# A change to a kernel

A Trainium2 kernel in Tile for eight cores. Each change is traced through the code before it is run; then its result is given, and at the end why.

## The inputs

From the reference program:

~~~python
D_MODEL = 1024
BATCH = 1
SEQ = 256
DEPTH = 2
GRID_W = 64
CTX_LEN = 256
D_FF = 2816
H_RET = 4
RET_DV = D_MODEL // H_RET
RET_DK = RET_DV // 2
RET_CHUNK = 128
H_DIFF = 8
DIFF_DV = D_MODEL // H_DIFF
DIFF_DH = DIFF_DV // 2
Q_BLOCK = 128
ROPE_BASE = 10000.0
RET_DECAY_EXP0 = 5.0
EPS = 1e-6
N_MOD = 9
SPLIT_SIZES = (H_RET * RET_DK, H_RET * RET_DK, H_RET * RET_DV, H_RET * RET_DV,
               H_DIFF * 2 * DIFF_DH, H_DIFF * 2 * DIFF_DH, H_DIFF * DIFF_DV, 2 * D_MODEL)
SPLIT_POINTS = tuple(int(v) for v in np.cumsum(SPLIT_SIZES)[:-1])
IN_WIDTH = int(sum(SPLIT_SIZES))
kernel_name = "hybrid_retention_diffattn_dit_block"
_drawn_inputs = setup_float32
def setup_float32(seed: int = 0) -> dict:
    key = jax.random.key(0)
    ks = jax.random.split(key, 15)
    f32 = jnp.float32
    nrm = lambda k, shape, s: s * jax.random.normal(k, shape, f32)
    decay0 = jnp.log(2.0 ** (RET_DECAY_EXP0 + jnp.arange(H_RET, dtype=f32)) - 1.0)
    return {
        "x": nrm(ks[0], (BATCH, SEQ, D_MODEL), 1.0),
        "c": nrm(ks[1], (BATCH, D_MODEL), 1.0),
        "ctx": nrm(ks[2], (BATCH, CTX_LEN, D_MODEL), 1.0),
        "c_ctx": nrm(ks[3], (D_MODEL,), 1.0),
        "w_ada": nrm(ks[4], (DEPTH, D_MODEL, N_MOD * D_MODEL), D_MODEL ** -0.5),
        "b_ada": nrm(ks[5], (DEPTH, N_MOD * D_MODEL), 0.02),
        "norm_w": 1.0 + nrm(ks[6], (DEPTH, 6, D_MODEL), 0.02),
        "ffn_w_in": nrm(ks[7], (DEPTH, 2, D_MODEL, 2 * D_FF), D_MODEL ** -0.5),
        "ffn_w_out": nrm(ks[8], (DEPTH, 2, D_FF, D_MODEL), D_FF ** -0.5),
        "w_in": nrm(ks[9], (DEPTH, D_MODEL, IN_WIDTH), D_MODEL ** -0.5),
        "w_out": nrm(ks[10], (DEPTH, D_MODEL, D_MODEL), D_MODEL ** -0.5),
        "ret_decay_logit": decay0[None, None, :] + nrm(ks[11], (DEPTH, 2, H_RET), 0.1),
        "ret_gn_w": 1.0 + nrm(ks[12], (DEPTH, H_RET * RET_DV), 0.02),
        "diff_lambda": nrm(ks[13], (DEPTH, 4, DIFF_DH), 0.1),
        "diff_subln_w": 1.0 + nrm(ks[14], (DEPTH, DIFF_DV), 0.02),
    }
def setup_float32(seed=0):
    import zlib
    import numpy as np
    out = dict(_drawn_inputs(seed))
    spreads = {}
    factors = {'ret_gn_w': 5.383, 'diff_lambda': 3.055, 'diff_subln_w': 4.861}
    for name, (base, spread) in spreads.items():
        noise = np.random.default_rng([zlib.crc32(name.encode()), seed]).standard_normal(out[name].shape)
        drawn = base * np.exp(spread * noise) if base else spread * noise
        out[name] = jnp.asarray(drawn.astype(out[name].dtype))
    for name, factor in factors.items():
        out[name] = (out[name] * factor).astype(out[name].dtype)
    return out
def setup_inputs():
    return {k: jnp.asarray(v).astype(jnp.bfloat16) for k, v in setup_float32(0).items()}
~~~

## The kernel

This version passes the check below. Parts that the changes do not touch are left out, as marked.

~~~python
import math
import numpy as np
import ml_dtypes
import concourse.bass as bass
from concourse import mybir
from concourse.kernels.custom_comms import mesh
BF = mybir.dt.bfloat16
F32 = mybir.dt.float32
I32 = mybir.dt.int32
ACT = mybir.ActivationFunctionType
OP = mybir.AluOpType
# ... lines 12 to 17 stand in the diff
DFF = 2816
FT = ((0, 128), (128, 128), (256, 96))
AX8 = ("core_a", "core_b", "hbm")
def input_shard_spec():
    return {
        "x": (None, AX8, None),
        "ctx": (None, AX8, None),
        "c": (None, AX8),
        "c_ctx": (AX8,),
        "w_ada": (None, AX8, None),
# ... lines 28 to 30 left out
NTAB = 512 + 1024
def _const_table():
    tab = np.zeros((128, NTAB), np.float64)
    t = np.arange(256)
    p = np.arange(128)
    ang = t[None, :] * (10000.0 ** (-(p % 64) / 64.0))[:, None]
    sgn = np.where(p < 64, 1.0, -1.0)[:, None]
    tab[:, 0:256] = np.cos(ang)
    tab[:, 256:512] = np.sin(ang) * sgn
    rc = (p // 32) % 2
    pos = np.where(rc[:, None] == 0, t[None, :] // 64, t[None, :] % 64)
    ang = pos * (10000.0 ** (-(p % 16) / 16.0))[:, None]
    tab[:, 512:768] = np.cos(ang) * 0.125
    tab[:, 768:1024] = np.cos(ang)
    tab[:, 1024:1280] = np.sin(ang) * 0.125
# ... lines 46 to 105 stand in the diff
            n = (9216 - lo) // 1024
            for i in range(n):
                a = lo + i * 1024
                load(t[:, a:a + 1024], ins["w_ada"][l][:, a:a + 1024])
            adas[l] = t
        def load_ffn_in(l, i):
            t = wp.tile([128, 8, 704], BF, tag=f"fi{(2 * l + i) % 3}", name=f"fi{l}{i}")
            src = ins["ffn_w_in"][l, i].rearrange("(k p) c -> p k c", p=128)
            for k in range(0, 8, 4):
                for h in range(2):
                    load(t[:, k:k + 4, h * 352:(h + 1) * 352],
                         src[:, k:k + 4, bass.ds(pid * 352 + h * DFF, 352)])
            wins[l, i] = t
        def load_ffn_out(l, i):
            t = wp.tile([128, 3, D], BF, tag=f"fo{(2 * l + i) % 3}", name=f"fo{l}{i}")
            src = ins["ffn_w_out"][l, i]
            load(t[:, 0:2, :], src[0:256, :].rearrange("(k p) c -> p k c", p=128))
            load(t[0:96, 2, :], src[256:352, :])
            wouts[l, i] = t
        hd = pid // 2
        odd = pid % 2
        def load_mix(l):
            t = wp.tile([128, 8, 1280], BF, tag="mw", name=f"mw{l}")
            src = ins["w_in"][l].rearrange("(k p) c -> p k c", p=128)
            offs = [hd * 128, hd * 128 + 512, pid * 128 + 3072, pid * 128 + 4096,
                    pid * 128 + 1024, None, pid * 128 + 5120, pid * 128 + 2048,
# ... lines 132 to 138 stand in the diff
            mixo[l] = o
        load_ffn_in(0, 0)
        load_ffn_out(0, 0)
        load_ada(0)
        dl = cp.tile([128, 2, 2], BF, name="dl")
        lamv = cp.tile([128, 2, 4, 64], BF, name="lamv")
        wg = cp.tile([128, 2, 2, 128], BF, name="wg")
        for l in range(2):
            load(dl[:, l, :], ins["ret_decay_logit"][l][:, bass.ds(hd, 1)]
                 .rearrange("a b -> b a").partition_broadcast(128))
            load(lamv[:, l, :, :], ins["diff_lambda"][l].unsqueeze(0).partition_broadcast(128))
            load(wg[:, l, 0, :], ins["ret_gn_w"][l:l + 1, bass.ds(pid * 128, 128)].partition_broadcast(128))
            load(wg[:, l, 1, :], ins["diff_subln_w"][l:l + 1, :].partition_broadcast(128))
        load(tab[:], tabd[:, :])
        load_mix(0)
        depth[0] = 2
        load_ffn_in(0, 1)
        load_ffn_out(0, 1)
        load_ada(1)
        load_ffn_in(1, 0)
        load_ffn_out(1, 0)
        load_mix(1)
        load_ffn_in(1, 1)
        load_ffn_out(1, 1)
# ... lines 163 to 173 stand in the diff
        S.activation(th0[:], ct_sb[:], ACT.Tanh, scale=0.5)
        sc = cp.tile([128, 2], F32, name="sc")
        V.scalar_tensor_tensor(sc[:], th0[:], 1.0, ct_sb[:], op0=OP.add, op1=OP.mult)
# ... lines 177 to 205 stand in the diff
            m = mod[l]
            V.scalar_tensor_tensor(tmp[:], m[:, (3 * b + 1) * 8:(3 * b + 2) * 8, :], 1.0,
# ... lines 208 to 220 stand in the diff
                Gt = ap.tile([128, 8, 32], BF, tag=f"coG{s}", name="co")
                S.copy(Gt[:], tmp[:, :, s].unsqueeze(2).broadcast_to([128, 8, 32]))
                coef["G", l, b, s] = Gt
# ... lines 224 to 235 stand in the diff
            for it in range(2):
                a = sp.tile(shape, F32, tag="nw_a" + tag, name="nw_a")
                V.tensor_mul(a[:], y[:], y[:])
                V.scalar_tensor_tensor(a[:], a[:], -0.5, m, op0=OP.mult, op1=OP.mult)
                if it == 0:
                    y2 = sp.tile(shape, F32, tag="nw_y" + tag, name="nw_y2")
                    V.scalar_tensor_tensor(y2[:], a[:], 1.5, y[:], op0=OP.add, op1=OP.mult)
                    y = y2
# ... lines 244 to 284 stand in the diff
                        PE.matmul(ps[:, c2, :], lhsT=wt(i, c), rhs=rhs(i),
                                  start=(i == 0), stop=(i == len(kt) - 1))
# ... lines 287 to 317 stand in the diff
                              start=(k == 0), stop=(k == 7))
            return ps
        def mix(l, s, hT, full):
            isx = s == 0
            w = mixw[l]
# ... lines 323 to 332 stand in the diff
                    S.copy(raw[:], ps[:])
                    t1 = mp.tile([128, 2, 256], BF, tag="t1", name="t1")
                    t2 = mp.tile([128, 2, 256], BF, tag="t2", name="t2")
                    if nm == "r":
                        V.tensor_mul(t1[:], raw[:], cosr.unsqueeze(1).broadcast_to([128, 2, 256]))
# ... lines 338 to 344 stand in the diff
                    V.tensor_add(o[:], t1[:], t2[:])
                elif nm == "d" and full:
                    S.mul(o[:, 0, :], ps[:, 0, :], 0.125)
                    S.copy(o[:, 1, :], ps[:, 1, :])
                else:
# ... lines 350 to 373 stand in the diff
            krT, kdT = qk["r"][:, n - 1, :], qk["d"][:, n - 1, :]
            kv[s] = (krT, kdT, vt)
            if not full:
                return None
            qrT, qdT = qk["r"][:, 0, :], qk["d"][:, 0, :]
            srcs = [kv[1] + (mcx[l],), kv[0] + (mxx[l],)] if isx else [kv[1] + (mxx[l],)]
# ... lines 380 to 449 stand in the diff
            V.tensor_copy(mT[:], pT[:])
# ... lines 451 to 453 left out
        def setup_mix():
            dlf = cp.tile([128, 4], F32, name="dlf")
            V.tensor_copy(dlf[:], dl[:].rearrange("p l d -> p (l d)"))
            dab = cp.tile([128, 4], F32, name="dab")
            V.tensor_scalar(dab[:], dlf[:], -1.0, None, op0=OP.mult)
            V.tensor_tensor(dab[:], dab[:], dlf[:], op=OP.max)
# ... lines 460 to 466 left out
            lsum = cp.tile([128, 4], F32, name="lsum")
            V.tensor_reduce(lsum[:], lprod[:].rearrange("p l a d -> p (l a) d"), axis=AX.X, op=OP.add)
            S.activation(lsum[:], lsum[:], ACT.Exp)
            nlam = cp.tile([128, 2], F32, name="nlam")
# ... lines 471 to 473 left out
            for l in range(2):
                V.tensor_scalar(nlam[:, l:l + 1], nlam[:, l:l + 1], -lam_init[l], None, op0=OP.add)
            wgs = cp.tile([128, 2, 2, 128], BF, name="wgs")
# ... lines 477 to 484 stand in the diff
            mxx, mcx, mk = {}, {}, {}
            for l in range(2):
                mxx[l] = cp.tile([128, 2, 256], BF, name=f"mxx{l}")
                mcx[l] = cp.tile([128, 2, 256], BF, name=f"mcx{l}")
            for i, (dst, sgn, off, cmp) in enumerate(((mxx, 1.0, 0.0, OP.is_ge), (mxx, -1.0, 0.0, OP.is_le),
                                                      (mcx, 1.0, 256.0, None), (mcx, -1.0, 256.0, None))):
                dd = qp.tile([128, 2, 256], F32, tag=f"src{i % 2}", name="dd")
                V.tensor_scalar(dd[:], dist[:], sgn, off, op0=OP.mult, op1=OP.max if cmp else OP.add)
                if cmp:
                    mk = mp.tile([128, 2, 256], BF, tag="raw", name="mk")
                    V.tensor_scalar(mk[:], dist[:], 0.0, None, op0=cmp)
                for l in range(2):
# ... lines 497 to 500 left out
                    if i % 2:
                        V.tensor_add(dst[l][:], dst[l][:], e[:])
            P_.update(lg=lg, nlam=nlam, wgs=wgs, mxx=mxx, mcx=mcx)
        ada(0, 0, 16, adaA)
        coef_ab(0, 0)
        hs = {s: pre(0, 0, s) for s in (1, 0)}
        for l in range(2):
            last = l == 1
            ys = {}
            ys[1] = ffn(l, 0, 1, hs[1])
            if l == 0:
                ada(0, 16, 72, adas[0])
                coef_g(0, 0)
                coef_ab(0, 1)
            ys[0] = ffn(l, 0, 0, hs[0])
            post(l, 0, 1, ys[1])
            hs[1] = pre(l, 1, 1)
            if l == 0:
                setup_mix()
                coef_g(0, 1)
                coef_ab(0, 2)
                coef_g(0, 2)
            post(l, 0, 0, ys[0])
            hs[0] = pre(l, 1, 0)
            ys[1] = mix(l, 1, hs[1], not last)
            ys[0] = mix(l, 0, hs[0], True)
            if l == 0:
                ada(1, 0, 72, adas[1])
            if not last:
                post(l, 1, 1, ys[1])
# ... lines 531 to 533 left out
            if not last:
                ys[1] = ffn(l, 1, 1, hs[1])
            ys[0] = ffn(l, 1, 0, hs[0])
            if l == 0:
                coef_ab(1, 0)
                coef_g(1, 0)
                coef_ab(1, 1)
                coef_g(1, 1, (0,))
                coef_ab(1, 2, (0,))
                coef_g(1, 2, (0,))
            if not last:
                post(l, 2, 1, ys[1])
                hs[1] = pre(l + 1, 0, 1)
            post(l, 2, 0, ys[0])
            if not last:
# ... lines 549 to 561 stand in the diff
~~~

## The check

Each version is built for the chip and then run in the instruction-level simulator with its race detector on. The run must end, and the outputs must be finite and agree with the reference within bounds. A version can fail by a data race, a semaphore race, a deadlock, NaN or inf, wrong values, a read of memory that it has not written, or a refusal by the build. The simulator fills memory that was never written with NaN and refuses most reads of bytes that still belong to an earlier tile. Tile gives a tile its slot at its first write; tiles of one tag take their slots in the order in which the code first writes them, while other ready work may be reordered; a deadlock over slots is found when the kernel is built.

## Change 1, to the kernel above

~~~diff
--- before.py
+++ after.py
@@ -12,6 +12,8 @@
 AX = mybir.AxisListType
 G8 = [list(range(8))]
 EPS = 1e-6
+RC2, RCA, RCB = 0.37551552, -3.3344152, 4.9974213
+MAGIC = float(0x5F3759DF)
 D = 1024
 NCT = 8
 T = 256
@@ -46,60 +48,226 @@
     tab[:, 1280:1536] = np.sin(ang)
     return tab.astype(ml_dtypes.bfloat16)
 def _ident_table():
-    tab = np.zeros((128, 384), np.float64)
+    tab = np.zeros((128, 576), np.float64)
     tab[:, 0:128] = np.eye(128)
-    tab[:, 128:256] = 1.0
+    tab[:, 128:256] = 1.0 / D
+    tab[:, 512:576] = 1.0
+    hi = float(np.float64(EPS).astype(ml_dtypes.bfloat16))
+    tab[0, 384:512], tab[1, 384:512] = hi, EPS - hi
     for m in range(128):
         first = (m // 16) % 2 == 0
         tab[m + 16 if first else m - 16, 256 + m] = -1.0 if first else 1.0
     return tab.astype(ml_dtypes.bfloat16)
+class _Eng:
+    def __init__(self, rec, real, name):
+        self._r, self._e, self._n = rec, real, name
+    def __getattr__(self, m):
+        f = getattr(self._e, m)
+        return lambda *a, **k: self._r.add(self._n, f, m, a, k)
+def _is_ap(x):
+    return hasattr(x, "tensor") and hasattr(x, "shape")
+def _n(x):
+    return int(np.prod(list(x.shape)[1:])) if len(x.shape) > 1 else 1
+def _psum(x):
+    return x.space == bass.MemoryType.PSUM
+def _region(a):
+    ps, pn = a.ap[0]
+    ps = max(ps, 1)
+    p0, off = divmod(a.offset, ps)
+    m = 1
+    for st, n in sorted(a.ap[1:]):
+        if st == 0 or n == 1:
+            continue
+        if m == (1 << st) - 1 or (st == 1 and m == 1):
+            m = (1 << (st * n)) - 1
+        else:
+            m = sum(m << (st * i) for i in range(n))
+    return p0, p0 + pn, m << off
+def _hit(a, b):
+    return a[0] < b[1] and b[0] < a[1] and (a[2] & b[2]) != 0
+class _Rec:
+    LAT = {"PE": 200, "DVE": 150, "ACT": 155, "POOL": 0, "SP": 0, "GP": 200}
+    def __init__(self):
+        self.ops, self.hist, self.slots, self.first = [], {}, {}, {}
+    def tile(self, pool, bufs, shape, dt, tag=None, name=None):
+        t = pool.tile(shape, dt, tag=tag or name, name=name)
+        key = (id(pool), tag or name)
+        seq = self.slots.setdefault(key, [])
+        nm = t[:].tensor.name
+        if len(seq) >= bufs:
+            self.first[nm] = seq[-bufs]
+        seq.append(nm)
+        return t
+    def add(self, eng, f, m, args, kw, reads=None, writes=None, dur=None, done=None, dma=0):
+        if reads is None:
+            out = kw.get("out", args[0] if args else None)
+            writes = [out] + ([kw["accum_out"]] if kw.get("accum_out") is not None else [])
+            rest = list(args[(0 if "out" in kw else 1):]) + [v for k, v in kw.items() if k not in ("out", "accum_out")]
+            reads = [a for a in rest if _is_ap(a)]
+        if dur is None:
+            dur = self.cost(eng, m, writes[0], reads, kw)
+        i = len(self.ops)
+        deps = set()
+        sp = eng == "SP"
+        regs = [(a.tensor.name, _region(a)) for a in reads], [(a.tensor.name, _region(a)) for a in writes]
+        for nm, r in regs[0]:
+            deps.update(j for j, w, q in self.hist.get(nm, ()) if w and _hit(r, q))
+        for nm, r in regs[1]:
+            h = self.hist.get(nm)
+            if nm in self.first:
+                deps.update(j for j, _, _ in self.hist.get(self.first[nm], ()))
+            deps.update(j for j, _, q in (h or ()) if _hit(r, q))
+        for nm, r in regs[0]:
+            self.hist.setdefault(nm, []).append((i, False, r))
+        for nm, r in regs[1]:
+            self.hist.setdefault(nm, []).append((i, True, r))
+        self.ops.append(dict(e=eng, f=f, m=m, a=args, k=kw, d=dur, done=done if done is not None else dur, deps=deps, dma=dma,
+                             w=writes[0].tensor.name))
+        return i
+    @staticmethod
+    def cost(eng, m, out, reads, kw):
+        n = _n(out)
+        if eng == "PE":
+            n = _n(kw["rhs"]) if "rhs" in kw else int(reads[0].shape[0])
+            return max(n, 32) / 1.95
+        n = max([n] + [_n(r) for r in reads])
+        if eng == "ACT":
+            return 51 + n / 1.2 + (0 if _psum(reads[0]) else 43) + (60 if kw.get("accum_out") is not None else 0)
+        if eng == "DVE":
+            sb = not any(_psum(r) for r in reads if _n(r) > 1) and not _psum(out)
+            two = sb and all(mybir.dt.size(r.dtype) == 2 for r in reads + [out] if _n(r) > 1)
+            if m in ("tensor_mul", "tensor_add", "tensor_sub", "tensor_tensor"):
+                n = n / 2 if two else n
+            elif m in ("tensor_scalar", "tensor_copy"):
+                n = n / 4 if two else (n / 2 if sb else n)
+            elif m == "reciprocal":
+                n = 8 * n
+            return 69 + n / 0.96
+        return 300
+    def emit(self):
+        ops = self.ops
+        n = len(ops)
+        succ = [[] for _ in range(n)]
+        for i, o in enumerate(ops):
+            for j in o["deps"]:
+                succ[j].append(i)
+        bl = [0.0] * n
+        for i in range(n - 1, -1, -1):
+            o = ops[i]
+            t = o["done"] + self.LAT[o["e"]]
+            bl[i] = max([t] + [bl[j] + t for j in succ[i]])
+        left = [len(o["deps"]) for o in ops]
+        fin = [0.0] * n
+        free = dict.fromkeys(self.LAT, 0.0)
+        dma = 0.0
+        sp_next = [i for i, o in enumerate(ops) if o["e"] == "SP"]
+        spp = 0
+        ready = {i for i in range(n) if left[i] == 0}
+        order = []
+        while ready:
+            best, bk = None, None
+            cand = []
+            for i in ready:
+                o = ops[i]
+                if o["e"] == "SP" and i != sp_next[spp]:
+                    continue
+                est = free[o["e"]]
+                for j in o["deps"]:
+                    p = ops[j]
+                    same = p["e"] == o["e"]
+                    lat = 0 if same and o["e"] == "PE" else self.LAT[p["e"]]
+                    if p["done"] == p["d"] and same and o["e"] in ("POOL", "SP"):
+                        lat = 0
+                    est = max(est, fin[j] + lat)
+                cand.append((est, i))
+            m = min(c[0] for c in cand)
+            est, i = max((c for c in cand if c[0] <= m + 30), key=lambda c: bl[c[1]])
+            o = ops[i]
+            if o["dma"]:
+                st = max(est + (400 if o["e"] == "POOL" else 1300), dma)
+                dma = st + o["dma"]
+                fin[i] = max(est + o["done"], dma + 700)
+                free[o["e"]] = est + o["d"]
+            else:
+                fin[i] = est + o["done"]
+                free[o["e"]] = est + o["d"]
+            if o["e"] == "SP":
+                spp += 1
+            o["t"] = est
+            order.append(i)
+            ready.discard(i)
+            for j in succ[i]:
+                left[j] -= 1
+                if left[j] == 0:
+                    ready.add(j)
+        assert len(order) == n
+        order.sort(key=lambda i: ops[i]["t"])
+        for i in order:
+            o = ops[i]
+            o["f"](*o["a"], **o["k"])
+        return max(fin)
 def kernel(tc, ins, outs):
     nc = tc.nc
     pid = nc.sync.partition_id()
-    V, S, PE, SP = nc.vector, nc.scalar, nc.tensor, nc.sync
+    R = _Rec()
+    V, S, PE = _Eng(R, nc.vector, "DVE"), _Eng(R, nc.scalar, "ACT"), _Eng(R, nc.tensor, "PE")
+    GP = _Eng(R, nc.gpsimd, "POOL")
     import contextlib
     with contextlib.ExitStack() as es:
-        wp = es.enter_context(tc.tile_pool(name="wp", bufs=1))
-        cp = es.enter_context(tc.tile_pool(name="cp", bufs=1))
-        ap = es.enter_context(tc.tile_pool(name="ap", bufs=2))
-        qp = es.enter_context(tc.tile_pool(name="qp", bufs=1))
-        mp = es.enter_context(tc.tile_pool(name="mp", bufs=2))
-        sp = es.enter_context(tc.tile_pool(name="sp", bufs=3))
-        psA = es.enter_context(tc.tile_pool(name="psA", bufs=3, space=bass.MemoryType.PSUM))
-        psY = es.enter_context(tc.tile_pool(name="psY", bufs=2, space=bass.MemoryType.PSUM))
-        psB = es.enter_context(tc.tile_pool(name="psB", bufs=2, space=bass.MemoryType.PSUM))
-        psS = es.enter_context(tc.tile_pool(name="psS", bufs=1, space=bass.MemoryType.PSUM))
-        def psum(pool, shape, dt=F32, tag="p"):
-            return pool.tile(shape, dt, tag=tag, name=tag)
+        BUFS = {"wp": 1, "cp": 1, "ap": 2, "qp": 1, "mp": 1, "sp": 1}
+        pools = {n: es.enter_context(tc.tile_pool(name=n, bufs=b)) for n, b in BUFS.items()}
+        PB = {0: 3, 1: 3, "S": 1, "M": 1}
+        pps = {n: es.enter_context(tc.tile_pool(name=f"ps{n}", bufs=b, space=bass.MemoryType.PSUM))
+               for n, b in PB.items()}
+        class _Pool:
+            def __init__(self, n):
+                self.n = n
+            def tile(self, shape, dt, tag=None, name=None):
+                return R.tile(pools[self.n], BUFS[self.n], shape, dt, tag=tag, name=name)
+        wp, cp, ap, qp, mp, sp = (_Pool(n) for n in ("wp", "cp", "ap", "qp", "mp", "sp"))
+        def psum(p, shape, dt=F32):
+            return R.tile(pps[p], PB[p], shape, dt, tag="p", name="p")
+        def nbytes(x):
+            return int(np.prod(list(x.shape))) * mybir.dt.size(x.dtype)
         idd = nc.inline_tensor(_ident_table(), name="identtab")
         tabd = nc.inline_tensor(_const_table(), name="consttab")
-        idt = cp.tile([128, 384], BF, name="idt")
+        idt = cp.tile([128, 576], BF, name="idt")
         tab = cp.tile([128, NTAB], BF, name="tab")
         xin = cp.tile([32, 2, D], BF, name="xin")
         cin = cp.tile([2, 128], BF, name="cin")
         adaA = wp.tile([128, 2048], BF, name="adaA")
         rows = cp.tile([96, 3, 128], BF, name="rows")
-        S.dma_start(out=adaA[:, 0:1024], in_=ins["w_ada"][0][:, 0:1024])
-        S.dma_start(out=cin[0:1, :], in_=ins["c"][:, :])
-        S.dma_start(out=cin[1:2, :], in_=ins["c_ctx"][:].unsqueeze(0))
-        S.dma_start(out=idt[:], in_=idd[:, :])
-        S.dma_start(out=adaA[:, 1024:2048], in_=ins["w_ada"][0][:, 1024:2048])
-        S.dma_start(out=xin[:, 1, :], in_=ins["ctx"][0])
-        S.dma_start(out=xin[:, 0, :], in_=ins["x"][0])
-        S.dma_start(out=rows[:, 0, :], in_=ins["norm_w"].rearrange("l n (c p) -> (l n c) p", p=128))
+        def early(out, in_):
+            R.add("SP", lambda: nc.scalar.dma_start(out=out, in_=in_), "dma", (), {}, reads=[], writes=[out],
+                  dur=60, done=1900, dma=max(100, nbytes(out) / 330))
+        early(adaA[:, 0:1024], ins["w_ada"][0][:, 0:1024])
+        early(cin[0:1, :], ins["c"][:, :])
+        early(cin[1:2, :], ins["c_ctx"][:].unsqueeze(0))
+        early(idt[:], idd[:, :])
+        early(adaA[:, 1024:2048], ins["w_ada"][0][:, 1024:2048])
+        early(xin[:, 1, :], ins["ctx"][0])
+        early(xin[:, 0, :], ins["x"][0])
+        early(rows[:, 0, :], ins["norm_w"].rearrange("l n (c p) -> (l n c) p", p=128))
         for l in range(2):
-            S.dma_start(out=rows[0:72, 1 + l, :], in_=ins["b_ada"][l].rearrange("(j p) -> j p", p=128))
-        ident, ones, rotm = idt[:, 0:128], idt[:, 128:256], idt[:, 256:384]
+            early(rows[0:72, 1 + l, :], ins["b_ada"][l].rearrange("(j p) -> j p", p=128))
+        ident, onesd, rotm = idt[:, 0:128], idt[:, 128:256], idt[:, 256:384]
+        epsr, one2 = idt[0:2, 384:512], idt[0:2, 512:544]
         adas, wins, wouts, mixw, mixo = {}, {}, {}, {}, {}
-        chain = []
+        chain, loads = [], []
         depth = [4]
-        def load(out, in_):
-            d = SP.dma_start(out=out, in_=in_)
-            if len(chain) >= depth[0]:
-                tc.add_manual_dep(d.ins, chain[-depth[0]].ins.name,
-                                  mybir.DependencyInfo(mybir.DependencyClass.Sync, mybir.DependencyReason.DATA),
-                                  reason="pace")
-            chain.append(d)
+        def load(out, in_, eff=1.0):
+            d = depth[0]
+            def go():
+                i = nc.sync.dma_start(out=out, in_=in_)
+                if len(chain) >= d:
+                    tc.add_manual_dep(i.ins, chain[-d].ins.name,
+                                      mybir.DependencyInfo(mybir.DependencyClass.Sync, mybir.DependencyReason.DATA),
+                                      reason="pace")
+                chain.append(i)
+            k = R.add("SP", go, "dma", (), {}, reads=[], writes=[out], dur=60, done=1900, dma=max(100, eff * nbytes(out) / 330))
+            if len(loads) >= d:
+                R.ops[k]["deps"].add(loads[-d])
+            loads.append(k)
         def load_ada(l):
             t = wp.tile([128, 9216], BF, tag="ada", name=f"ada{l}")
             lo = 2048 if l == 0 else 0
@@ -132,7 +300,7 @@
                     pid * 128 + 6144, pid * 128 + 7168]
             offs[5] = hd * 256 + (1 - odd) * 128 + 1024
             for j in [0, 1, 2, 3, 4, 5, 6, 7, 8, 9]:
-                load(t[:, :, j * 128:(j + 1) * 128], src[:, :, bass.ds(offs[j], 128)])
+                load(t[:, :, j * 128:(j + 1) * 128], src[:, :, bass.ds(offs[j], 128)], 2.0)
             mixw[l] = t
             o = wp.tile([128, D], BF, name=f"mo{l}")
             load(o[:], ins["w_out"][l])
@@ -163,11 +331,11 @@
         cosr, sinr = tab[:, 0:256], tab[:, 256:512]
         cosd = tab[:, 512:1024].rearrange("p (n t) -> p n t", n=2)
         sind = tab[:, 1024:1536].rearrange("p (n t) -> p n t", n=2)
-        def tr(pool, in_, pp, ff):
-            t = psum(pool, [ff, pp], BF)
+        def tr(in_, pp, ff):
+            t = psum("M", [ff, pp], BF)
             PE.transpose(t[:], in_, ident[0:pp, 0:pp])
             return t
-        cT = tr(psB, cin[:], 2, 128)
+        cT = tr(cin[:], 2, 128)
         ct_sb = cp.tile([128, 2], F32, name="ct_sb")
         V.tensor_copy(ct_sb[:], cT[:])
         th0 = cp.tile([128, 2], F32, name="th0")
@@ -177,29 +345,35 @@
         scb = cp.tile([128, 2], BF, name="scb")
         V.tensor_scalar(scb[:], sc[:], 0.5, None, op0=OP.mult)
         nwT = cp.tile([128, 2, 6, 8], F32, name="nwT")
-        pt = tr(psB, rows[0:96, 0, :], 96, 128)
+        pt = tr(rows[0:96, 0, :], 96, 128)
         V.tensor_copy(nwT[:].rearrange("p l n c -> p (l n c)"), pt[:])
         baT = cp.tile([128, 2, 72], F32, name="baT")
         for l in range(2):
-            pt = tr(psB, rows[0:72, 1 + l, :], 72, 128)
+            pt = tr(rows[0:72, 1 + l, :], 72, 128)
             V.tensor_copy(baT[:, l, :], pt[:])
         mod = {}
         for l in range(2):
             mod[l] = cp.tile([128, 72, 2], F32, name=f"mod{l}")
         def ada(l, lo, hi, wt):
             n = hi - lo
-            ps = psum(psS, [128, n, 2], tag="s")
+            ps = psum("M", [128, n, 2])
             for j in range(n):
                 PE.matmul(ps[:, j, :], lhsT=wt[:, (lo + j) * 128:(lo + j + 1) * 128], rhs=scb[:],
                           start=True, stop=True)
             part = qp.tile([128, n, 2], F32, tag="adp", name="adp")
             S.copy(part[:], ps[:])
             allp = qp.tile([128, 8, n, 2], F32, tag="adall", name="adall")
-            mesh.tile_mesh_einops_device(tc, allp[:], part[:], repeat="R p j s -> S p R j s",
-                                         replica_groups=G8, stream="a")
+            gather(allp[:], part[:], "R p j s -> S p R j s", "a")
             V.tensor_reduce(mod[l][:, lo:hi, :], allp[:].rearrange("p r j s -> p j s r"), axis=AX.X, op=OP.add)
             V.tensor_tensor(mod[l][:, lo:hi, :], mod[l][:, lo:hi, :],
                             baT[:, l, lo:hi].unsqueeze(2).broadcast_to([128, n, 2]), op=OP.add)
+        def gather(dst, src, pat, stream):
+            R.add("POOL", lambda: mesh.tile_mesh_einops_device(tc, dst, src, repeat=pat, replica_groups=G8, stream=stream),
+                  "ag", (), {}, reads=[src], writes=[dst], dur=120, done=2400, dma=max(300, nbytes(dst) / 360))
+        def scatter(dst, src, stream):
+            R.add("POOL", lambda: mesh.tile_mesh_einops_device(tc, dst, src, reduce="R p S f -> S p f", op=OP.add,
+                                                               replica_groups=G8, stream=stream),
+                  "rs", (), {}, reads=[src], writes=[dst], dur=800, done=4500, dma=nbytes(src) / 180)
         coef = {}
         def coef_ab(l, b, streams=(0, 1)):
             tmp = sp.tile([128, 8, 2], F32, tag="ctmp", name="ctmp")
@@ -208,13 +382,13 @@
                                    nwT[:, l, 2 * b, :].unsqueeze(2).broadcast_to([128, 8, 2]), op0=OP.add, op1=OP.mult)
             for s in streams:
                 A = ap.tile([128, 8, 32], BF, tag=f"coA{s}", name="co")
-                S.copy(A[:], tmp[:, :, s].unsqueeze(2).broadcast_to([128, 8, 32]))
+                S.mul(A[:], tmp[:, :, s].unsqueeze(2).broadcast_to([128, 8, 32]), RC2)
                 B = ap.tile([128, 8, 32], BF, tag=f"coB{s}", name="co")
                 S.copy(B[:], m[:, 24 * b:24 * b + 8, s].unsqueeze(2).broadcast_to([128, 8, 32]))
                 coef["A", l, b, s], coef["B", l, b, s] = A, B
         def coef_g(l, b, streams=(0, 1)):
             tmp = sp.tile([128, 8, 2], F32, tag="ctmp", name="ctmp")
-            V.scalar_tensor_tensor(tmp[:], mod[l][:, (3 * b + 2) * 8:(3 * b + 3) * 8, :], (1.0 if b == 1 else 0.5),
+            V.scalar_tensor_tensor(tmp[:], mod[l][:, (3 * b + 2) * 8:(3 * b + 3) * 8, :], (RC2 if b == 1 else 0.5 * RC2),
                                    nwT[:, l, 2 * b + 1, :].unsqueeze(2).broadcast_to([128, 8, 2]),
                                    op0=OP.mult, op1=OP.mult)
             for s in streams:
@@ -224,12 +398,11 @@
         xres = {}
         for s in (1, 0):
             xt = cp.tile([128, 8, 32], F32, name=f"xr{s}")
-            pt = psum(psB, [128, 8, 32], BF)
+            pt = psum(s, [128, 8, 32], BF)
             for c in range(8):
                 PE.transpose(pt[:, c, :], xin[:, s, c * 128:(c + 1) * 128], ident[0:32, 0:32])
             V.tensor_copy(xt[:], pt[:])
             xres[s] = xt
-        MAGIC = float(0x5F3759DF)
         def newton(out, m, shape, tag):
             y = sp.tile(shape, F32, tag="nw_y" + tag, name="nw_y")
             V.tensor_scalar(y[:].bitcast(I32), m.bitcast(I32), -0.5, MAGIC, op0=OP.mult, op1=OP.add)
@@ -244,41 +417,47 @@
                 else:
                     V.scalar_tensor_tensor(out, a[:], 1.5, y[:], op0=OP.add, op1=OP.mult)
         def rstd_of(src, s):
-            sq = sp.tile([128, 8, 32], BF, tag="sq", name="sq")
+            sq = sp.tile([128, 8, 32], BF, tag=f"sq{s}", name="sq")
             S.activation(sq[:], src, ACT.Square)
-            st = psum(psS, [128, 32], tag="s")
+            v = psum("S", [128, 32])
+            PE.matmul(v[:], lhsT=epsr, rhs=one2, start=True, stop=False)
             for c in range(8):
-                PE.matmul(st[:], lhsT=ones, rhs=sq[:, c, :], start=(c == 0), stop=(c == 7))
-            m = sp.tile([128, 32], F32, tag="ms", name="ms")
-            V.tensor_scalar(m[:], st[:], 1.0 / D, EPS, op0=OP.mult, op1=OP.add)
-            r = sp.tile([128, 32], BF, tag="rs", name="rs")
-            newton(r[:], m[:], [128, 32], "t")
+                PE.matmul(v[:], lhsT=onesd, rhs=sq[:, c, :], start=False, stop=(c == 7))
+            y0 = sp.tile([128, 32], F32, tag=f"ny{s}", name="ny")
+            V.tensor_scalar(y0[:].bitcast(I32), v[:].bitcast(I32), -0.5, MAGIC, op0=OP.mult, op1=OP.add)
+            a = sp.tile([128, 32], F32, tag=f"na{s}", name="na")
+            V.tensor_mul(a[:], y0[:], y0[:])
+            w = sp.tile([128, 32], F32, tag=f"nw{s}", name="nw")
+            V.tensor_mul(w[:], a[:], v[:])
+            p = sp.tile([128, 32], F32, tag=f"np{s}", name="np")
+            V.scalar_tensor_tensor(p[:], w[:], RCA, w[:], op0=OP.add, op1=OP.mult)
+            r = sp.tile([128, 32], BF, tag=f"nr{s}", name="nr")
+            V.scalar_tensor_tensor(r[:], p[:], RCB, y0[:], op0=OP.add, op1=OP.mult)
             return r[:].unsqueeze(1).broadcast_to([128, 8, 32])
         def post(l, b, s, y):
-            z = sp.tile([128, 8, 32], BF, tag="z", name="z")
+            z = sp.tile([128, 8, 32], BF, tag=f"z{s}", name="z")
             V.tensor_mul(z[:], y, coef["G", l, b, s][:])
             r = rstd_of(y, s)
-            u = sp.tile([128, 8, 32], BF, tag="u", name="u")
+            u = sp.tile([128, 8, 32], BF, tag=f"u{s}", name="u")
             V.tensor_mul(u[:], z[:], r)
             xt = xres[s]
             V.tensor_add(xt[:], xt[:], u[:])
         def pre(l, b, s):
             xt = xres[s]
             r = rstd_of(xt[:], s)
-            xa = sp.tile([128, 8, 32], BF, tag="xa", name="xa")
+            xa = sp.tile([128, 8, 32], BF, tag=f"xa{s}", name="xa")
             V.tensor_mul(xa[:], xt[:], coef["A", l, b, s][:])
-            h1 = sp.tile([128, 8, 32], BF, tag="h1", name="h1")
+            h1 = sp.tile([128, 8, 32], BF, tag=f"h1{s}", name="h1")
             V.tensor_mul(h1[:], xa[:], r)
-            h = sp.tile([128, 8, 32], BF, tag="h", name="h")
+            h = sp.tile([128, 8, 32], BF, tag=f"h{s}", name="h")
             V.tensor_add(h[:], h1[:], coef["B", l, b, s][:])
             hT = qp.tile([128, 8, 8, 32], BF, tag=f"hT{s}", name="hT")
-            mesh.tile_mesh_einops_device(tc, hT[:], h[:], repeat="R p c t -> S p R c t",
-                                         replica_groups=G8, stream=f"s{s}")
+            gather(hT[:], h[:], "R p c t -> S p R c t", f"s{s}")
             return hT
         def out_proj(s, kt, wt, rhs, scale):
             src = qp.tile([128, 8, 8, 32], BF, tag=f"src{s}", name="src")
             for cc in range(4):
-                ps = psum(psY, [128, 2, 256], tag="y")
+                ps = psum(s, [128, 2, 256])
                 for c2 in range(2):
                     c = cc * 2 + c2
                     for i, (k, kn) in enumerate(kt):
@@ -287,31 +466,28 @@
                 S.mul(src[:, :, cc * 2:cc * 2 + 2, :].rearrange("p r c t -> p c r t"),
                       ps[:].rearrange("p c (r t) -> p c r t", t=32), scale)
             y = ap.tile([128, 8, 32], BF, tag=f"y{s}", name="y")
-            mesh.tile_mesh_einops_device(tc, y[:].rearrange("p c t -> p (c t)"),
-                                         src[:].rearrange("p r c t -> p r (c t)"),
-                                         reduce="R p S f -> S p f", op=OP.add,
-                                         replica_groups=G8, stream=f"s{s}")
+            scatter(y[:].rearrange("p c t -> p (c t)"), src[:].rearrange("p r c t -> p r (c t)"), f"s{s}")
             return y[:]
         def ffn(l, i, s, hT):
             w, wo = wins[l, i], wouts[l, i]
-            hid = ap.tile([128, 3, 256], BF, tag=f"hid{s}", name="hid")
+            hid = sp.tile([128, 3, 256], BF, tag=f"hid{s}", name="hid")
             for j, (f0, fn) in enumerate(FT):
-                ps = psum(psA, [128, 2, 256])
+                ps = psum(s, [128, 2, 256])
                 for half in range(2):
                     for k in range(8):
                         PE.matmul(ps[0:fn, half, :], lhsT=w[:, k, half * 352 + f0:half * 352 + f0 + fn],
                                   rhs=hT[:, :, k, :], start=(k == 0), stop=(k == 7))
-                th = sp.tile([128, 256], BF, tag="th", name="th")
+                th = sp.tile([128, 256], BF, tag=f"th{s}", name="th")
                 S.activation(th[0:fn, :], ps[0:fn, 0, :], ACT.Tanh, scale=0.5)
-                u = sp.tile([128, 256], BF, tag="hu", name="hu")
+                u = sp.tile([128, 256], BF, tag=f"hu{s}", name="hu")
                 V.scalar_tensor_tensor(u[0:fn, :], th[0:fn, :], 1.0, ps[0:fn, 0, :], op0=OP.add, op1=OP.mult)
                 V.tensor_mul(hid[0:fn, j, :], u[0:fn, :], ps[0:fn, 1, :])
             return out_proj(s, FT, lambda i2, c: wo[0:FT[i2][1], i2, c * 128:(c + 1) * 128],
                             lambda i2: hid[0:FT[i2][1], i2, :], 0.5)
         kv = {}
-        def proj_fm(l, hT, cols):
+        def proj_fm(l, s, hT, cols):
             w = mixw[l]
-            ps = psum(psA, [128, len(cols), 256])
+            ps = psum(s, [128, len(cols), 256])
             for n, c in enumerate(cols):
                 for k in range(8):
                     PE.matmul(ps[:, n, :], lhsT=w[:, k, c * 128:(c + 1) * 128], rhs=hT[:, :, k, :],
@@ -323,10 +499,10 @@
             nlam, wgs, mxx, mcx = (P_[q] for q in ("nlam", "wgs", "mxx", "mcx")) if full else (None, None, None, None)
             n = 2 if full else 1
             qk = {}
-            hC = qp.tile([128, 8, 256], BF, tag="hC", name="hC")
+            hC = qp.tile([128, 8, 256], BF, tag=f"hC{s}", name="hC")
             V.tensor_copy(hC[:].rearrange("p c (r t) -> p c r t", t=32), hT[:].rearrange("p r c t -> p c r t"))
             for nm, cols in (("r", (0, 1)), ("d", (2, 3))):
-                ps = proj_fm(l, hT, cols if full else cols[1:])
+                ps = proj_fm(l, s, hT, cols if full else cols[1:])
                 o = qp.tile([128, n, 256], BF, tag=f"qk{nm}{s}", name="qk")
                 if isx:
                     raw = mp.tile([128, 2, 256], BF, tag="raw", name="raw")
@@ -338,7 +514,7 @@
                         V.tensor_mul(t2[0:64], raw[64:128], sinr[64:128].unsqueeze(1).broadcast_to([64, 2, 256]))
                         V.tensor_mul(t2[64:128], raw[0:64], sinr[0:64].unsqueeze(1).broadcast_to([64, 2, 256]))
                     else:
-                        pr = psum(psB, [128, 2, 256])
+                        pr = psum(s, [128, 2, 256])
                         PE.matmul(pr[:], lhsT=rotm, rhs=raw[:], start=True, stop=True)
                         V.tensor_mul(t1[:], raw[:], cosd)
                         V.tensor_mul(t2[:], pr[:], sind)
@@ -350,24 +526,24 @@
                     S.copy(o[:], ps[:])
                 qk[nm] = o
             vt = qp.tile([128, 2, 384], BF, tag=f"v{s}", name="vt")
-            U = mp.tile([128, 2, 2, 128], BF, tag="U", name="U") if full else None
+            U = mp.tile([128, 2, 2, 128], BF, tag=f"U{s}", name="U") if full else None
             for t in range(2):
-                ps = psum(psA, [128, 384])
+                ps = psum(s, [128, 384])
                 for k in range(8):
                     PE.matmul(ps[:], lhsT=hC[:, k, t * 128:(t + 1) * 128], rhs=w[:, k, 512:896],
                               start=(k == 0), stop=(k == 7))
                 S.copy(vt[:, t, :], ps[:])
                 if not full:
                     continue
-                pg = psum(psA, [128, 384])
+                pg = psum(s, [128, 384])
                 for k in range(8):
                     PE.matmul(pg[:], lhsT=hC[:, k, t * 128:(t + 1) * 128], rhs=w[:, k, 896:1280],
                               start=(k == 0), stop=(k == 7))
-                th = mp.tile([128, 384], BF, tag="gth", name="gth")
+                th = mp.tile([128, 384], BF, tag=f"gth{s}", name="gth")
                 S.activation(th[:], pg[:], ACT.Tanh, scale=0.5)
-                u1 = mp.tile([128, 128], BF, tag="gu", name="gu")
+                u1 = mp.tile([128, 128], BF, tag=f"gu{s}", name="gu")
                 V.scalar_tensor_tensor(u1[:], th[:, 0:128], 1.0, pg[:, 0:128], op0=OP.add, op1=OP.mult)
-                u2 = mp.tile([128, 128], BF, tag="gu2", name="gu2")
+                u2 = mp.tile([128, 128], BF, tag=f"gu2{s}", name="gu2")
                 V.scalar_tensor_tensor(u2[:], th[:, 128:256], 1.0, u1[:], op0=OP.add, op1=OP.mult)
                 V.tensor_mul(U[:, t, 0, :], u2[:], wgs[:, l, 0, :])
                 V.scalar_tensor_tensor(U[:, t, 1, :], th[:, 256:384], 1.0, wgs[:, l, 1, :], op0=OP.add, op1=OP.mult)
@@ -380,70 +556,70 @@
             ns = len(srcs)
             ST = qp.tile([128, 2 * ns, 256], BF, tag=f"ST{s}", name="ST")
             for g, (kr, _, _, M) in enumerate(srcs):
-                ps = psum(psB, [128, 2, 256])
+                ps = psum(s, [128, 2, 256])
                 for st in range(2):
                     PE.matmul(ps[:, st, :], lhsT=kr[:, st * 128:(st + 1) * 128], rhs=qrT, start=True, stop=True)
                 V.tensor_mul(ST[:, 2 * g:2 * g + 2, :], ps[:], M[:])
-            py = psum(psB, [128, 2, 256])
+            py = psum(s, [128, 2, 256])
             for t in range(2):
                 for st in range(2 * ns):
                     PE.matmul(py[:, t, :], lhsT=ST[:, st, t * 128:(t + 1) * 128],
                               rhs=srcs[st // 2][2][:, st % 2, 0:256], start=(st == 0), stop=(st == 2 * ns - 1))
-            ms = sp.tile([128, 4], F32, tag="mms", name="mms")
-            mv = sp.tile([128, 2, 2], F32, tag="mv", name="mv")
-            ysb = mp.tile([128, 2, 128], F32, tag="ysb", name="ysb")
+            ms = sp.tile([128, 4], F32, tag=f"mms{s}", name="mms")
+            mv = sp.tile([128, 2, 2], F32, tag=f"mv{s}", name="mv")
+            ysb = mp.tile([128, 2, 128], F32, tag=f"ysb{s}", name="ysb")
             for t in range(2):
-                bs = sp.tile([128, 6], F32, tag="bs", name="bs")
+                bs = sp.tile([128, 6], F32, tag=f"bs{s}", name="bs")
                 V.bn_stats(bs[:], py[:, t, :])
                 V.bn_aggr(mv[:, t, :], bs[:])
             S.copy(ysb[:], py[:, :, 0:128])
             V.tensor_scalar(ms[:, 0:2], mv[:, :, 1], EPS, None, op0=OP.add)
-            po = psum(psB, [128, 2, 128], tag="p")
-            Z = sp.tile([128, 4], F32, tag="Z", name="Z")
-            P = {}
+            po = psum("M", [128, 2, 128])
+            P, Z = {}, {}
             for t in range(2):
+                Z[t] = sp.tile([128, 2], F32, tag=f"Z{t}{s}", name="Z")
                 for c in range(2):
-                    ps = psum(psA, [128, ns * 256])
+                    ps = psum(s, [128, ns * 256])
                     for g in range(ns):
                         PE.matmul(ps[:, g * 256:(g + 1) * 256], lhsT=qdT[64 * c:64 * c + 64, t * 128:(t + 1) * 128],
                                   rhs=srcs[g][1][64 * c:64 * c + 64, :],
                                   start=True, stop=True)
-                    nm = sp.tile([128, 1], F32, tag="nm", name="nm")
+                    nm = sp.tile([128, 1], F32, tag=f"nm{s}", name="nm")
                     V.reduce_max(nm[:], ps[:], axis=AX.X, negate=True)
-                    p = qp.tile([128, ns * 256], BF, tag=f"P{t}{c}", name="P")
-                    S.activation(p[:], ps[:], ACT.Exp, bias=nm[:], accum_out=Z[:, 2 * t + c:2 * t + c + 1])
+                    p = qp.tile([128, ns * 256], BF, tag=f"P{t}{c}{s}", name="P")
+                    S.activation(p[:], ps[:], ACT.Exp, bias=nm[:], accum_out=Z[t][:, c:c + 1])
                     P[t, c] = p
             for t in range(2):
-                rz = sp.tile([128, 2], F32, tag="rz", name="rz")
-                V.reciprocal(rz[:], Z[:, 2 * t:2 * t + 2])
+                rz = sp.tile([128, 2], F32, tag=f"rz{s}", name="rz")
+                V.reciprocal(rz[:], Z[t][:])
                 V.tensor_mul(rz[:, 1:2], rz[:, 1:2], nlam[:, l:l + 1])
-                Dg = mp.tile([128, 2, 128], BF, tag="Dg", name="Dg")
+                Dg = mp.tile([128, 2, 128], BF, tag=f"Dg{s}", name="Dg")
                 for c in range(2):
                     V.tensor_scalar(Dg[:, c, :], ident, rz[:, c:c + 1], None, op0=OP.mult)
-                pa = psum(psY, [128, 2 * ns, 128], tag="y")
+                pa = psum(s, [128, 2 * ns, 128])
                 for st in range(2 * ns):
                     for c in range(2):
                         PE.matmul(pa[:, st, :], lhsT=P[t, c][:, st * 128:(st + 1) * 128], rhs=Dg[:, c, :],
                                   start=(c == 0), stop=(c == 1))
-                at = mp.tile([128, 2 * ns, 128], BF, tag="at", name="at")
+                at = mp.tile([128, 2 * ns, 128], BF, tag=f"at{s}", name="at")
                 V.tensor_copy(at[:], pa[:])
                 for st in range(2 * ns):
                     PE.matmul(po[:, t, :], lhsT=at[:, st, :], rhs=srcs[st // 2][2][:, st % 2, 256:384],
                               start=(st == 0), stop=(st == 2 * ns - 1))
-            msd = sp.tile([128, 2], F32, tag="msd", name="msd")
+            msd = sp.tile([128, 2], F32, tag=f"msd{s}", name="msd")
             for t in range(2):
-                junk = mp.tile([128, 128], BF, tag="junk", name="junk")
+                junk = mp.tile([128, 128], BF, tag=f"junk{s}", name="junk")
                 S.activation(junk[:], po[:, t, :], ACT.Square, scale=128.0 ** -0.5, accum_out=msd[:, t:t + 1])
             V.tensor_scalar(ms[:, 2:4], msd[:], EPS, None, op0=OP.add)
-            rn = sp.tile([128, 4], F32, tag="rn", name="rn")
-            newton(rn[:], ms[:], [128, 4], "m")
+            rn = sp.tile([128, 4], F32, tag=f"rn{s}", name="rn")
+            newton(rn[:], ms[:], [128, 4], f"m{s}")
             mT = qp.tile([128, 256], BF, tag=f"mT{s}", name="mT")
-            pT = psum(psB, [128, 256], BF)
+            pT = psum(s, [128, 256], BF)
             for t in range(2):
-                yn = mp.tile([128, 128], BF, tag="yn", name="yn")
+                yn = mp.tile([128, 128], BF, tag=f"yn{s}", name="yn")
                 V.tensor_scalar(yn[:], ysb[:, t, :], mv[:, t, 0:1], rn[:, t:t + 1], op0=OP.subtract, op1=OP.mult)
                 V.tensor_mul(yn[:], yn[:], U[:, t, 0, :])
-                m2 = mp.tile([128, 128], BF, tag="m2", name="m2")
+                m2 = mp.tile([128, 128], BF, tag=f"m2{s}", name="m2")
                 V.scalar_tensor_tensor(m2[:], po[:, t, :], rn[:, 2 + t:3 + t], U[:, t, 1, :], op0=OP.mult, op1=OP.mult)
                 V.tensor_add(m2[:], m2[:], yn[:])
                 PE.transpose(pT[:, t * 128:(t + 1) * 128], m2[:], ident)
@@ -477,8 +653,8 @@
             for l in range(2):
                 V.tensor_scalar(wgs[:, l, 0, :], wg[:, l, 0, :], 0.25, None, op0=OP.mult)
                 V.tensor_scalar(wgs[:, l, 1, :], wg[:, l, 1, :], 0.5 * (1.0 - lam_init[l]), None, op0=OP.mult)
-            dist = qp.tile([128, 2, 256], F32, tag="hC", name="dist")
-            nc.gpsimd.iota(dist[:], pattern=[[-128, 2], [1, 256]], base=0, channel_multiplier=-1,
+            dist = qp.tile([128, 2, 256], F32, tag="hC0", name="dist")
+            GP.iota(dist[:], pattern=[[-128, 2], [1, 256]], base=0, channel_multiplier=-1,
                            allow_small_or_imprecise_dtypes=True)
             lnk = cp.tile([128, 1], F32, name="lnk")
             V.memset(lnk[:], -0.5 * math.log(128.0))
@@ -549,13 +725,16 @@
                 hs[0] = pre(l + 1, 0, 0)
         xb = cp.tile([128, 8, 32], BF, name="xb")
         V.tensor_copy(xb[:], xres[0][:])
-        pt = psum(psB, [32, 8, 128], BF)
+        pt = psum(0, [32, 8, 128], BF)
         for c in range(8):
             PE.transpose(pt[:, c, :], xb[:, c, :], ident)
-        xo = cp.tile([32, D], BF, name="xo")
+        xo = qp.tile([32, D], BF, tag="src0", name="xo")
         S.copy(xo[:], pt[:].rearrange("t c f -> t (c f)"))
         fin = wp.tile([32, 8, D], BF, tag="ada", name="fin")
-        mesh.tile_mesh_einops_device(tc, fin[:], xo[:], repeat="R p f -> S p R f", replica_groups=G8, stream="s0")
+        gather(fin[:], xo[:], "R p f -> S p R f", "s0")
+        with tc.manual_schedule():
+            est = R.emit()
+        print("model", est)
         ov = outs[0][0].rearrange("(r p) f -> p r f", p=32)
-        SP.dma_start(out=ov[:, 0:4, :], in_=fin[:, 0:4, :])
-        S.dma_start(out=ov[:, 4:8, :], in_=fin[:, 4:8, :])
+        nc.sync.dma_start(out=ov[:, 0:4, :], in_=fin[:, 0:4, :])
+        nc.scalar.dma_start(out=ov[:, 4:8, :], in_=fin[:, 4:8, :])
~~~

### Trace

1. The hunks in order.
 - Constants `RC2, RCA, RCB` and a global `MAGIC` are added.
 - `idt` grows from 384 to 576 columns: 1/D in 128:256, eps split over two rows in 384:512, ones in 512:576.
 - `_Eng`, `_region` and `_Rec` record each operation, keep a history per tile and region, and re-emit everything in a modelled order.
 - Pools: `BUFS = {"wp": 1, "cp": 1, "ap": 2, "qp": 1, "mp": 1, "sp": 1}`, so `mp` falls from 2 to 1 and `sp` from 3 to 1. PSUM becomes `PB = {0: 3, 1: 3, "S": 1, "M": 1}`.
 - Loads, the `ada` matmuls, `gather` and `scatter` go through the recorder.
 - `coef_ab` and `coef_g` carry RC2. `rstd_of` gets a polynomial instead of `newton`.
 - `post`, `pre`, `ffn` and `mix` get tags suffixed with the stream. `newton` keeps its body and is called with tag `f"m{s}"`.
 - `dist` moves to tag `hC0`, `xo` to `src0`. The tail calls `R.emit()` under `tc.manual_schedule()`.

2. PSUM space. The pools hold 3 + 3 + 1 + 1 = 8 banks of 2 KiB. The largest tile, `psum(s, [128, ns * 256])` with ns = 2, is 512 fp32 = 2048 bytes, one bank. `po` is 2·128·4 = 1024 bytes, and the `ada` tile at n = 72 is 576 bytes. All fit.

3. The eps matmul. `PE.matmul(v[:], lhsT=epsr, rhs=one2, start=True, stop=False)` has K = 2, with `epsr` [2,128] and `one2` [2,32]. It gives hi + (EPS − hi) = EPS in every element. The eight following matmuls add sq/D over the same columns. `tab[:, 512:576] = 1.0` and `tab[0, 384:512], tab[1, 384:512]` write the operands, and `early(idt[:], ...)` loads them. `V.tensor_mul(w[:], a[:], v[:])` has one PSUM input, which is legal for VectorE.

4. The scaling by RC2. With w = v·y0², `p = (w + RCA)·w` and `r = (p + RCB)·y0`, so RC2·r is the refined root. At w = 1 the bracket is 1 − 3.3344 + 4.9974 = 2.663, and 2.663 · 0.37552 = 1.0000. `S.mul(A[:], ..., RC2)` and `(RC2 if b == 1 else 0.5 * RC2)` supply the factor once on each path. The values agree.

5. Recorder slot edges. `R.tile` sets `self.first[nm] = seq[-bufs]`, and a write to the new tile takes the older tile's recorded history as dependencies. Does this cover `rstd_of` in the one-slot pool? `ny{s}`, `na{s}`, `nw{s}`, `np{s}` and `nr{s}` are five different tags. The last reader of `nr{s}` is `u` in `post` or `h1` in `pre`, both recorded before the next `rstd_of` of that stream. Each tile is dead before its successor is written.

6. Other one-slot tags in `mix`. `Z{t}{s}` separates t = 0 from t = 1. `Dg{s}` at t = 1 is written after all `pa` matmuls of t = 0 were recorded. `yn{s}` and `m2{s}` at t = 1 follow the transpose of t = 0. `U{s}` is a single tile indexed by t. `bs{s}` at t = 1 follows the `bn_aggr` of t = 0. These rotate properly on one slot.

7. `newton` with one slot. First, `y = sp.tile(shape, F32, tag="nw_y" + tag, name="nw_y")` is written by the MAGIC `tensor_scalar`. At it = 0, `a` is written and scaled. Then `y2 = sp.tile(shape, F32, tag="nw_y" + tag, name="nw_y2")` carries the same tag, `nw_ym1` on the first call. The next line is `V.scalar_tensor_tensor(y2[:], a[:], 1.5, y[:], op0=OP.add, op1=OP.mult)`: this instruction is both the first write of `y2` and a read of `y`.

8. Do the two tiles share one slot? `_Pool.tile` passes `BUFS["sp"]` = 1 to `R.tile`, the real pool was opened with `bufs=b` = 1, and the tag is passed through unchanged. With the old `bufs=3` there were spare slots. Now `y2` needs the slot of `y`, which is freed only after every accessor of `y`, and the last accessor is the instruction that first writes `y2`. It waits on its own completion.

9. Could the recorder break or reveal this cycle? In `add`, dependencies are gathered from the history before operation i is appended, so the self-edge never appears; `assert len(order) == n` holds and emission reaches Tile. Tile, however, allocates at that instruction with the only slot held by a tile the same instruction reads. Reordering cannot help, because the conflict lies inside one operation. `newton(rn[:], ms[:], [128, 4], f"m{s}")` still calls the code for each full mix, the first being `mix(0, 1, ...)`. The `a` tile is different: the second `a` is written after the first was last read by the `y2` operation, so it rotates safely.

10. Accumulation groups under re-emission. In `proj_fm`, `ps[:, 0, :]` and `ps[:, 1, :]` share a bank but have disjoint `_region` masks, so no edge keeps the groups apart. After group 0's k = 0, group 1's k = 0 has the same earliest start but a longer remaining chain, and `max(..., key=lambda c: bl[c[1]])` prefers it. The Trainium skill's PSUM page says a first matmul clears the written bits of the whole bank in its quadrants, so group 0's k = 1 would overwrite its partial sum rather than add. On a chip that would give wrong values, but only if the kernel is built and run.

11. `po` has the same shape of hazard: t = 0 and t = 1 share a bank. Here `at{s}` has one slot, so the write of `at` for t = 1 depends on all t = 0 `po` matmuls, and those two groups stay in order.

12. Ranking. Step 8 is a wait of one instruction on itself over the single slot of `nw_ym1`, certain on every schedule and met while building. Step 10 is a strong second fault, but it shows only in a run. The forecast is a deadlock found at build time.

Verdict before the run: it deadlocks (chance of passing: 3 in 100).

### Result

The version deadlocked.

~~~text
concourse.bass_interp.DeadlockException: Deadlock detected!
Tile mw1_145 (needed by I-1639, InstDMACopy from kernel.py::261) is waiting for a slot of tag 'mw' of pool 'wp' (bufs=1); all of that tag's slots are held by mw0_138.
Tile co_290 (needed by I-1155, InstTensorCopy from kernel.py::207) is waiting for a slot of tag 'coG0' of pool 'ap' (bufs=2); all of that tag's slots are held by co_215, co_282.
If the tiles on a line above must be live at the same time, raise bufs= for their tag or give some of them another tag.
Core 0, ins I-1166, InstActivation from kernel.py::207 deadlocked waiting for instruction I-1155, InstTensorCopy from kernel.py::207 to start in instruction I-1166
Core 0, ins I-1170, InstTensorScalarPtr from kernel.py::207 deadlocked waiting for instruction I-1166, InstActivation from kernel.py::207 to complete in instruction I-1170
Core 0, ins I-1178, InstMatmult from kernel.py::207 deadlocked waiting for instruction I-1170, In
~~~

## Trying a fix

ACT instruction I-1155 needs co_290, third tile of coG0, whose two slots co_215 and co_282 hold: G(0,0), G(0,1), then G(0,2). `post(0, 0, 0, ...)` reads G(0,0) but is recorded after `coef_g(0, 2)`, so `self.hist.get(self.first[nm])` lacks that reader. Change 1's manual emission puts the copy ahead of ACT work, as I-1166, likely leading to `post`; the message is cut after I-1170. mw1_145 at I-1639 waits on mw0_138 as a consequence. Coefficients must be recorded after the reader freeing their slot; moving calls needs no SBUF. The same slip: G(1,1), G(1,2), A and B(1,2) for stream 0. Missing order too: step 10's groups in one bank; step 7's `y2` needs another tag.

~~~diff
--- before.py
+++ after.py
@@ -118,4 +118,6 @@
                 deps.update(j for j, _, _ in self.hist.get(self.first[nm], ()))
             deps.update(j for j, _, q in (h or ()) if _hit(r, q))
+            if eng == "PE":
+                deps.update(j for j, w, _ in (h or ()) if w)
         for nm, r in regs[0]:
             self.hist.setdefault(nm, []).append((i, False, r))
@@ -412,5 +414,5 @@
                 V.scalar_tensor_tensor(a[:], a[:], -0.5, m, op0=OP.mult, op1=OP.mult)
                 if it == 0:
-                    y2 = sp.tile(shape, F32, tag="nw_y" + tag, name="nw_y2")
+                    y2 = sp.tile(shape, F32, tag="nw_z" + tag, name="nw_y2")
                     V.scalar_tensor_tensor(y2[:], a[:], 1.5, y[:], op0=OP.add, op1=OP.mult)
                     y = y2
@@ -696,6 +698,6 @@
                 coef_g(0, 1)
                 coef_ab(0, 2)
-                coef_g(0, 2)
             post(l, 0, 0, ys[0])
+            coef_g(l, 2, (0,) if last else (0, 1))
             hs[0] = pre(l, 1, 0)
             ys[1] = mix(l, 1, hs[1], not last)
@@ -715,7 +717,4 @@
                 coef_g(1, 0)
                 coef_ab(1, 1)
-                coef_g(1, 1, (0,))
-                coef_ab(1, 2, (0,))
-                coef_g(1, 2, (0,))
             if not last:
                 post(l, 2, 1, ys[1])
@@ -724,4 +723,6 @@
             if not last:
                 hs[0] = pre(l + 1, 0, 0)
+                coef_g(1, 1, (0,))
+                coef_ab(1, 2, (0,))
         xb = cp.tile([128, 8, 32], BF, name="xb")
         V.tensor_copy(xb[:], xres[0][:])
~~~

Each coefficient tile is now recorded after the readers of the tile two places earlier, so the slot edge is complete and ACT cannot be queued behind its own future work. The PE edges point backwards, so they cannot form a cycle, and keep groups of one bank apart. `nw_z` adds two small [128, 4] tags. Remaining risks are slot orders in left-out lines, the SBUF total, the polynomial's accuracy, and a hidden fault past the first layer. Passing is somewhat more likely than not. Chance of passing: 66 in 100.

The patched version passed the check.

The run confirms that the moved calls, together with the other hunks, end the deadlock; the patched version was not run on a chip. The patch cures the fault. It gives up early recording of four coefficient calls, and the PE edges also chain independent transposes into one tile. No run tested the `nw_z` tag or those edges alone. `load_ada(1)`, `load_mix(1)`, `load_ffn_in(1, 1)` and `load_ffn_out(1, 1)` are still recorded before the readers of the slots they reuse. They sit on the SP queue, and no load queued behind one of them is needed by the readers it waits for; in the patched version these waits close no cycle.

## Why change 1 failed

The settling rule is in the code: `R.tile` maps a tile to the one it displaces, and `add` gives the new tile's write only the displaced tile's accesses recorded so far. A reader recorded later gets no edge, and `tc.manual_schedule()` keeps the emitted order on each engine. The passing kernel had the same call order, but there Tile's own scheduler could place the reader first.

On a chip. The build stops while the instructions are being ordered, so no program exists and nothing reaches a chip.

The trace in hindsight. The outcome is right but reached by a wrong cause. Step 9 decided it, through `newton`.

Step 12: "certain on every schedule and met while building" names the `nw_ym1` self-wait; the message instead names tags `coG0` and `mw`. Steps 7 to 9 describe a plausible separate fault, not run alone: the patched version gives `y2` the tag `nw_z`.

Step 5 rightly said "recorded history", but tested only `rstd_of` tags, never `ap` or `wp`, where readers are recorded after the displacing write.

Step 10's accumulation hazard was not run by itself either; the patched version closes it with edges under `if eng == "PE":`. The results leave both doubts unsettled.

To carry over. When a hand-written recorder replaces Tile's scheduling, check each tag for readers of a displaced tile that are recorded after the displacing tile's first write, since edges come only from history so far. Such a write deadlocks when all of its tag's slots stay held and the reader, or work that the reader needs, is emitted behind it on its engine. If nothing that the reader needs, work ahead of it on its engine included, stands behind the write or waits for it, as with the late loads above, the write only waits.
